# A change to a kernel

A Trainium2 kernel in Tile for eight cores. Each change is traced through the code before it is run; then its result is given, and at the end why.

## The inputs

From the reference program:

~~~python
D_MODEL = 1024
BATCH = 1
SEQ = 1024
DEPTH = 1
MEM_LEN = 256
NORM_EPS = 1e-6
GDN_HEADS = 8
GDN_DK = 128
GDN_DV = 128
GDN_CONV = 4
GDN_CHUNK = 64
DIFF_HEADS = 8
DIFF_DH = 64
DIFF_Q_BLOCK = 128
MEM_HEADS = 4
MEM_DH = 256
N_BRANCH = 3
GDN_W = GDN_HEADS * GDN_DV
GDN_QKV_W = 2 * GDN_HEADS * GDN_DK + GDN_W
DIFF_W = DIFF_HEADS * 2 * DIFF_DH
MEM_W = MEM_HEADS * MEM_DH
IN_SPLITS = (GDN_QKV_W, GDN_HEADS, GDN_HEADS, GDN_W, DIFF_W, DIFF_W, DIFF_W, DIFF_W, MEM_W, MEM_W, N_BRANCH * D_MODEL)
IN_COLS = sum(IN_SPLITS)
kernel_name = "hybrid_gdn_diffattn_memxattn_gated_merge"
_drawn_inputs = setup_float32
def setup_float32(seed: int = 0) -> dict:
    key = jax.random.key(0)
    ks = jax.random.split(key, 20)
    f32 = jnp.float32
    nrm = lambda k, shape, scale: jax.random.normal(k, shape, f32) * scale
    x = nrm(ks[0], (BATCH, SEQ, D_MODEL), 1.0)
    mem = nrm(ks[1], (BATCH, MEM_LEN, D_MODEL), 1.0)
    pre_norm_w = 1.0 + nrm(ks[2], (DEPTH, D_MODEL), 0.02)
    post_norm_w = 1.0 + nrm(ks[3], (DEPTH, D_MODEL), 0.02)
    w_in = nrm(ks[4], (DEPTH, D_MODEL, IN_COLS), D_MODEL ** -0.5)
    gdn_conv_w = nrm(ks[5], (DEPTH, GDN_CONV, GDN_QKV_W), GDN_CONV ** -0.5)
    gdn_a_log = jnp.log(jax.random.uniform(ks[6], (DEPTH, GDN_HEADS), f32, 1.0, 16.0))
    dt = jnp.exp(jax.random.uniform(ks[7], (DEPTH, GDN_HEADS), f32, math.log(1e-3), math.log(1e-1)))
    gdn_dt_bias = dt + jnp.log(-jnp.expm1(-dt))
    gdn_norm_w = 1.0 + nrm(ks[8], (DEPTH, GDN_DV), 0.02)
    diff_lambda = nrm(ks[9], (DEPTH, 4, DIFF_DH), 0.1)
    diff_norm_w = 1.0 + nrm(ks[10], (DEPTH, 2 * DIFF_DH), 0.02)
    mem_norm_w = 1.0 + nrm(ks[11], (DEPTH, D_MODEL), 0.02)
    w_mem_kv = nrm(ks[12], (DEPTH, D_MODEL, 2 * MEM_W), D_MODEL ** -0.5)
    w_br_gdn = nrm(ks[13], (DEPTH, GDN_W, D_MODEL), GDN_W ** -0.5)
    w_br_diff = nrm(ks[14], (DEPTH, DIFF_W, D_MODEL), DIFF_W ** -0.5)
    w_br_mem = nrm(ks[15], (DEPTH, MEM_W, D_MODEL), MEM_W ** -0.5)
    w_out = nrm(ks[16], (DEPTH, D_MODEL, D_MODEL), D_MODEL ** -0.5)
    return {"x": x, "mem": mem, "pre_norm_w": pre_norm_w, "post_norm_w": post_norm_w, "w_in": w_in, "gdn_conv_w": gdn_conv_w, "gdn_a_log": gdn_a_log, "gdn_dt_bias": gdn_dt_bias, "gdn_norm_w": gdn_norm_w, "diff_lambda": diff_lambda, "diff_norm_w": diff_norm_w, "mem_norm_w": mem_norm_w, "w_mem_kv": w_mem_kv, "w_br_gdn": w_br_gdn, "w_br_diff": w_br_diff, "w_br_mem": w_br_mem, "w_out": w_out}
def setup_float32(seed=0):
    import zlib
    import numpy as np
    out = dict(_drawn_inputs(seed))
    spreads = {}
    factors = {'post_norm_w': 4.244,
     'gdn_norm_w': 4.863,
     'diff_lambda': 5.746,
     'diff_norm_w': 5.578,
     'mem_norm_w': 8.0}
    for name, (base, spread) in spreads.items():
        noise = np.random.default_rng([zlib.crc32(name.encode()), seed]).standard_normal(out[name].shape)
        drawn = base * np.exp(spread * noise) if base else spread * noise
        out[name] = __import__('jax').numpy.asarray(drawn.astype(out[name].dtype))
    for name, factor in factors.items():
        out[name] = (out[name] * factor).astype(out[name].dtype)
    return out
def setup_inputs():
    return {k: jnp.asarray(v).astype(jnp.bfloat16) for k, v in setup_float32(0).items()}
~~~

## The kernel

This version passes the check below. Parts that the changes do not touch are left out, as marked.

~~~python
import math
import numpy as np
import ml_dtypes
import concourse.bass as bass
from concourse import mybir
from concourse.libnrt import (
    PhysicalAddress,
    TRN2_NUM_CORES_PER_NODE,
    get_dma_mask_from_physical,
    logical_to_physical_core_id,
)
from concourse.kernels.custom_comms.operand import DstId, remote_transfer
BF = mybir.dt.bfloat16
F32 = mybir.dt.float32
AF = mybir.ActivationFunctionType
ALU = mybir.AluOpType
AX = mybir.AxisListType.X
GROUPS = [list(range(8))]
EPS = 1e-6
def input_shard_spec():
    return {}
def _tables():
    i = np.arange(128)
    cols = [np.eye(128)]
    cols.append(np.where(i[None, :] > i[:, None], -1e30, 0.0))
    cols.append((i[:, None] > i[None, :]).astype(np.float64))
    cols.append((i[None, :] >= i[:, None]).astype(np.float64))
    for b in (2, 4, 8, 16, 32, 64):
        j, n = i[:, None], i[None, :]
        ok = (j // (2 * b) == n // (2 * b)) & (j % (2 * b) < b) & (n % (2 * b) >= b)
        cols.append(-ok.astype(np.float64))
    n, j = i[:, None], i[None, :]
    cols.append(-((j // 2 == n // 2) & (j % 2 == 0) & (n % 2 == 1)).astype(np.float64))
    cb = np.concatenate(cols, axis=1).astype(ml_dtypes.bfloat16)
    u = (i[:, None] <= i[None, :]).astype(np.float32)
# ... lines 36 to 43 left out
def kernel(tc, ins, outs):
    nc = tc.nc
    V, S, G, T = nc.vector, nc.scalar, nc.gpsimd, nc.tensor
    SP = nc.sync
    x = ins["x"]
    w_in = ins["w_in"]
    out = outs[0]
    pid = nc.partition_id()
    cb_np, u_np, bias_np = _tables()
    cb_d = nc.inline_tensor(cb_np, name="cb_tab")
    u_d = nc.inline_tensor(u_np, name="u_tab")
    bias_d = nc.inline_tensor(bias_np, name="bias_tab")
    with (
        tc.sbuf_pool(name="wb", bufs=7) as wb,
        tc.sbuf_pool(name="cst", bufs=1) as cst,
        tc.sbuf_pool(name="tp", bufs=12) as tp,
        tc.sbuf_pool(name="f4", bufs=2) as f4p,
        tc.sbuf_pool(name="wk1", bufs=1) as wk1,
        tc.sbuf_pool(name="m4", bufs=2) as m4,
        tc.sbuf_pool(name="up", bufs=3) as up,
        tc.sbuf_pool(name="wk", bufs=2) as wk,
        tc.psum_pool(name="g", bufs=3) as g_pool,
        tc.psum_pool(name="pj", bufs=2) as pj_pool,
        tc.psum_pool(name="sc", bufs=1) as sc_pool,
        tc.psum_pool(name="sm", bufs=1) as sm_pool,
    ):
        def wtile(name):
            return wb.tile([128, 8, 512], BF, name=name, tag="wbig")
        def c2k(name, shape=[128, 8, 128], dt=BF):
            return cst.tile(shape, dt, name=name)
        def t2k(name):
            return tp.tile([128, 8, 128], BF, name=name, tag="t")
        def u2k(name, shape=[128, 8, 128]):
            return up.tile(shape, BF, name=name, tag="u")
        def f4(name, shape=[128, 8, 128], dt=F32):
            return f4p.tile(shape, dt, name=name, tag="f4")
        def pj(name="pjt"):
            return pj_pool.tile([128, 512], F32, name=name, tag="pj")
        def gt(name, shape=[128, 4, 128], dt=F32):
            return g_pool.tile(shape, dt, name=name, tag="g")
        def sct(name):
            return sc_pool.tile([128, 1024], F32, name=name, tag="sc")
        def smt(name, shape=[128, 8, 128]):
            return sm_pool.tile(shape, BF, name=name, tag="sm")
        def small(name, n=8, dt=F32):
            return cst.tile([128, n], dt, name=name)
        f2 = lambda t: t[:].rearrange("p a b -> p (a b)")
        flat = lambda ap: ap.rearrange("p a b -> p (a b)")
        flip = [0]
        def evac(o, i):
            flip[0] ^= 1
            if flip[0]:
                S.copy(o, i)
            else:
                V.tensor_copy(o, i)
        cb = cst.tile([128, 11, 128], BF, name="cb")
        ident, causal, strictL, upI = cb[:, 0, :], cb[:, 1, :], cb[:, 2, :], cb[:, 3, :]
        one_t = cst.tile([128, 1], BF, name="one_t")
# ... lines 102 to 106 left out
        xts = [wb.tile([128, 4, 1024], BF, name=f"xt{a}", tag="wbig") for a in range(2)]
        hT = cst.tile([128, 8, 1024], BF, name="hT")
        xr = x[0].rearrange("(t p) d -> p t d", p=128)
        wT3 = wb.tile([128, 3, 8, 128], BF, name="wT3", tag="wbig")
        wDK = wb.tile([128, 2, 8, 128], BF, name="wDK", tag="wbig")
        wR = wb.tile([128, 8, 384], BF, name="wR", tag="wbig")
        wTn = lambda n_: wT3[:, n_, :, :] if n_ < 3 else wDK[:, n_ - 3, :, :]
        prowA = cst.tile([8, 128], BF, name="prowA")
        prowB = cst.tile([12, 128], BF, name="prowB")
        prowC = cst.tile([10, 128], BF, name="prowC")
# ... lines 117 to 121 left out
        wab = cst.tile([128, 8, 16], BF, name="wab")
        u32 = cst.tile([128, 128], F32, name="u32")
        lamb = cst.tile([128, 2, 2, 64], BF, name="lamb")
        def load_x(a):
            SP.dma_start(xts[a // 2][:, 2 * (a % 2) : 2 * (a % 2) + 2, :], xr[:, 2 * a : 2 * a + 2, :])
        def load_w(dst, base, mult, width, eng=SP):
            eng.dma_start(
                dst,
                w_in[0, :, bass.ds(pid * mult + base, width)].rearrange("(k p) c -> p k c", p=128),
            )
        load_x(0)
        SP.dma_start(cb[:, 0, :], cb_d[:, 0:128])
        SP.dma_start(prowA[:], ins["pre_norm_w"][0].rearrange("(k p) -> k p", p=128))
        load_x(1)
        load_w(wTn(1), 1024, 128, 128)
        load_x(2)
        load_x(3)
        for n_ in range(3):
            SP.dma_start(
                prowB[4 * n_ : 4 * n_ + 4, :], ins["gdn_conv_w"][0, :, bass.ds(pid * 128 + 1024 * n_, 128)]
            )
        load_w(wTn(0), 0, 128, 128)
        load_w(wTn(2), 2048, 128, 128)
        SP.dma_start(wab[:], w_in[0, :, 3072:3088].rearrange("(k p) c -> p k c", p=128))
        SP.dma_start(adb[:, 0:1], ins["gdn_a_log"][0, bass.ds(pid, 1)].partition_broadcast(128))
        SP.dma_start(adb[:, 1:2], ins["gdn_dt_bias"][0, bass.ds(pid, 1)].partition_broadcast(128))
        SP.dma_start(u32[:], u_d[:, :])
        SP.dma_start(cb[:, 1:11, :], cb_d[:, 128:1408].rearrange("p (a b) -> p a b", b=128))
        load_w(wTn(3), 4112, 128, 128)
        load_w(wTn(4), 5136, 128, 128)
        load_w(wR[:, :, 0:128], 3088, 128, 128)
        load_w(wR[:, :, 128:256], 7184, 128, 128)
        load_w(wR[:, :, 256:384], 6160, 128, 128)
        SP.dma_start(prowC[0:8, :], ins["mem_norm_w"][0].rearrange("(k p) -> k p", p=128))
        SP.dma_start(prowC[8:9, :], ins["gdn_norm_w"][0].unsqueeze(0))
        SP.dma_start(prowC[9:10, :], ins["diff_norm_w"][0].unsqueeze(0))
        SP.dma_start(lamb[:], ins["diff_lambda"][0].rearrange("(a b) d -> a b d", a=2).partition_broadcast(128))
        kA = c2k("kA")
        qA = c2k("qA")
        kB = c2k("kB")
        qB = c2k("qB")
        bsl = bias_d[bass.ds(pid, 1), 0, :, :].rearrange("a r s -> (a r) s")
        SP.dma_start(f2(kA)[64:128, :], bsl)
        SP.dma_start(f2(kB)[0:64, :], bsl)
        SP.dma_start(f2(qA)[64:128, :], bias_d[8, 1, :, :])
        SP.dma_start(f2(qB)[0:64, :], bias_d[8, 1, :, :])
        memt = m4.tile([128, 2, 1024], BF, name="memt", tag="m4")
        SP.dma_start(memt[:], ins["mem"][0].rearrange("(t p) d -> p t d", p=128))
        hid = pid // 2
        par = pid % 2
        wkv = wtile("wkv")
        wkvd = ins["w_mem_kv"][0].rearrange("(k p) c -> p k c", p=128)
        SP.dma_start(wkv[:, :, 0:256], wkvd[:, :, bass.ds(hid * 256, 256)])
        SP.dma_start(wkv[:, :, 256:512], wkvd[:, :, bass.ds(hid * 256 + 1024, 256)])
        wmq = wtile("wmq")
        wir = w_in[0].rearrange("(k p) c -> p k c", p=128)
        SP.dma_start(wmq[:, :, 0:256], wir[:, :, bass.ds(hid * 256 + 8208, 256)])
        SP.dma_start(wmq[:, :, 256:512], wir[:, :, bass.ds(hid * 256 + 9232, 256)])
        hsel = cst.tile([128, 8, 512], BF, name="hsel")
        mhalf = small("mhalf", 8)
        V.memset(mhalf[:], -0.5)
        def rsqrt(dst, src, n):
            G.tensor_tensor(dst, src, mhalf[:, 0:n], ALU.pow)
        rcv = {key: c2k(f"rcv_{key}") for key in ("gdn", "diff", "mem")}
        oT_gdn = c2k("oT_gdn")
        y = c2k("y")
        fo = c2k("fo")
        oT_diff = c2k("oT_diff")
        Zt = {1: rcv["gdn"], 2: oT_gdn, 3: y, 4: fo, 5: oT_diff}
        def columns(dst, rows, n):
            pt = smt("ptc", [128, 128])
            T.transpose(pt[:, 0:n], rows[:], ident[0:n, 0:n])
            V.tensor_copy(dst[:], pt[:, 0:n])
        ss = small("ss", 8)
        m2 = small("m2", 8)
        rs = small("rs", 8)
        rs5 = small("rs5", 8)
        Rb = cst.tile([128, 1024], BF, name="Rb")
        pre = []
        for n_ in range(3):
            p_ = tp.tile([128, 1028], BF, name=f"pre{n_}", tag="t")
            V.memset(p_[:, 0:4], 0.0)
            pre.append(p_)
        def rows(pr):
            return xts[pr // 2][:, 2 * (pr % 2) : 2 * (pr % 2) + 2, :]
        def square(pr, st):
            if st:
                junk = wk.tile([128, 1024], BF, name="junkd", tag="pd")
            else:
                junk = wk1.tile([128, 1024], BF, name="junk", tag="junk")
            xv = rows(pr)[:, st, :]
            c = 2 * pr + st
            if st:
                V.scalar_tensor_tensor(junk[:], xv, 1.0, xv, ALU.mult, ALU.mult, accum_out=ss[:, c : c + 1])
            else:
                S.activation(junk[:], xv, AF.Square, accum_out=ss[:, c : c + 1])
        def turn(pr):
            pts = []
            for kh in range(2):
                pt = gt("pt", [128, 4, 256], BF)
                for kk_ in range(4):
                    k = 4 * kh + kk_
                    for st in range(2):
                        T.transpose(
                            pt[:, kk_, st * 128 : st * 128 + 128], rows(pr)[:, st, k * 128 : (k + 1) * 128], ident
                        )
                pts.append(pt)
            return pts
        def turned(pr, pts):
            cols = slice(pr * 256, pr * 256 + 256)
            V.tensor_tensor(
                hT[:, 0:4, cols], pts[0][:], prew[:, 0:4].unsqueeze(2).to_broadcast([128, 4, 256]), ALU.mult
            )
            for kk_ in range(4):
                S.activation(hT[:, 4 + kk_, cols], pts[1][:, kk_, :], AF.Copy, scale=prew[:, 4 + kk_ : 5 + kk_])
        def rstd(hf):
            sl = slice(4 * hf, 4 * hf + 4)
            V.tensor_scalar(m2[:, sl], ss[:, sl], 1.0 / 1024, EPS, ALU.mult, ALU.add)
            rsqrt(rs[:, sl], m2[:, sl], 4)
        def spread(hf):
            dg = wk.tile([128, 4, 128], BF, name="dg", tag="dg")
            for st in range(4):
                V.tensor_scalar(dg[:, st, :], ident, rs[:, 4 * hf + st : 4 * hf + st + 1], None, ALU.mult)
            rp = sct("rp")
            T.matmul(rp[:, 0:512], onesb, flat(dg[:]), start=True, stop=True)
            S.copy(Rb[:, hf * 512 : hf * 512 + 512], rp[:, 0:512])
        def project(n_, half, ps, ks):
            for k in ks:
                T.matmul(ps[:], wTn(n_)[:, k, :], hT[:, k, half * 512 : half * 512 + 512], start=k == 0, stop=k == 7)
        def projected(n_, half, ps):
            V.tensor_tensor(
                pre[n_][:, 4 + half * 512 : 4 + half * 512 + 512], ps[:], Rb[:, half * 512 : half * 512 + 512], ALU.mult
            )
# ... lines 255 to 261 left out
        A = t2k("A")
        X = t2k("X")
        XT = t2k("XT")
# ... lines 265 to 268 left out
        def silu2(dst, ps):
            th = wk.tile([128, 512], BF, name="cth", tag="cth")
            S.activation(th[:], ps, AF.Tanh, scale=0.5)
            V.scalar_tensor_tensor(dst, th[:], 1.0, ps, ALU.add, ALU.mult)
        def conv_mm(n_, hf):
            cps = gt("cps")
            for c in range(4):
                o = 1 + (4 * hf + c) * 128
                for t in range(4):
                    T.matmul(cps[:, c, :], pre[n_][:, o + t : o + t + 128], diag[:, 4 * n_ + t, :], start=t == 0, stop=t == 3)
            return cps
        def conv_rows(n_, hf, dst):
            cps = conv_mm(n_, hf)
            silu2(flat(dst[:, 4 * hf : 4 * hf + 4, :]), flat(cps[:]))
        bc4 = lambda ap: ap.unsqueeze(2).to_broadcast([128, 4, 128])
        halves = [(hf, slice(4 * hf, 4 * hf + 4)) for hf in range(2)]
        def norm_k(hf):
            cs = slice(4 * hf, 4 * hf + 4)
            V.tensor_tensor(sq[:, cs, :], s2k[:, cs, :], s2k[:, cs, :], ALU.mult)
            V.tensor_reduce(ssq[:, cs], sq[:, cs, :], AX, ALU.add)
            V.tensor_scalar(rr[:, cs], ssq[:, cs], 4 * EPS, None, ALU.add)
            rsqrt(rr[:, cs], rr[:, cs], 4)
        def scaled_k(hf):
            for c in range(4 * hf, 4 * hf + 4):
                V.tensor_scalar(kn[:, c, :], s2k[:, c, :], rr[:, c : c + 1], None, ALU.mult)
        EG = t2k("EG")
# ... lines 295 to 298 left out
        E = t2k("E")
        EL = t2k("EL")
        EU = t2k("EU")
        def spread_g(hf):
            Gb = gt("Gb")
            for c in range(4):
                T.matmul(Gb[:, c, :], g[:, 4 * hf + c : 4 * hf + c + 1].to_broadcast([128, 128]), u32[:], start=True, stop=True)
            return Gb
        def decay(hf, Gb):
            cs = slice(4 * hf, 4 * hf + 4)
            V.tensor_tensor(aD[:, cs, :], Gb[:], Gc[:, cs].unsqueeze(2).to_broadcast([128, 4, 128]), ALU.subtract)
            V.tensor_tensor(kdl[:, cs], Gb[:, :, 127], Gc[:, cs], ALU.subtract)
            S.activation(EG[:, cs, :], Gb[:], AF.Exp)
            S.activation(gl[:, cs], Gb[:, :, 127], AF.Exp)
            V.scalar_tensor_tensor(flat(aD[:, cs, :]), flat(aD[:, cs, :]), -1.0, flat(aD[:, cs, :]), ALU.mult, ALU.max)
            S.activation(E[:, cs, :], aD[:, cs, :], AF.Exp, scale=-1.0)
            G.tensor_tensor(EL[:, cs, :], E[:, cs, :], strictL.unsqueeze(1).to_broadcast([128, 4, 128]), ALU.mult)
        def turn_k(hf, cs):
            pt = gt("pt2", [128, 4, 128], BF)
            for c in range(4):
                T.transpose(pt[:, c, :], kn[:, 4 * hf + c, :], ident)
            S.copy(kT[:, cs, :], pt[:])
        def pair_k(hf, cs):
            kk = gt("kk")
            for c in range(4):
                T.matmul(kk[:, c, :], kT[:, 4 * hf + c, :], kT[:, 4 * hf + c, :], start=True, stop=True)
            for c in range(4):
                ci = 4 * hf + c
                V.scalar_tensor_tensor(A[:, ci, :], kk[:, c, :], beta[:, ci : ci + 1], EL[:, ci, :], ALU.mult, ALU.mult)
            V.tensor_tensor(X[:, cs, :], A[:, cs, :], neg1.unsqueeze(1).to_broadcast([128, 4, 128]), ALU.mult)
            V.tensor_tensor(X[:, cs, :], X[:, cs, :], ident.unsqueeze(1).to_broadcast([128, 4, 128]), ALU.add)
        def turn_x(hf, cs):
            pt = gt("pt3", [128, 4, 128], BF)
            for c in range(4):
                T.transpose(pt[:, c, :], X[:, 4 * hf + c, :], ident)
            return S.copy(XT[:, cs, :], pt[:])
        ET = mybir.EngineType
        with tc.manual_schedule(engines={ET.PE, ET.DVE, ET.Activation}):
            columns(prew, prowA, 8)
            square(0, 0)
# ... lines 339 to 345 left out
            turned(2, p2)
            k0 = pj()
            project(1, 0, k0, range(4))
            p3 = turn(3)
# ... lines 350 to 354 left out
            square(2, 1)
            q0 = pj()
            project(0, 0, q0, range(8))
            projected(1, 0, k0)
# ... lines 359 to 361 left out
            projected(0, 0, q0)
            v0 = pj()
            project(2, 0, v0, range(8))
            abp = gt("abp")
# ... lines 366 to 373 left out
        diag = cst.tile([128, 12, 128], BF, name="diag")
# ... lines 375 to 383 left out
        zz = cst.tile([128, 8, 256], BF, name="zz")
        zs, dzs = zz[:, :, 0:128], zz[:, :, 128:256]
        vd = c2k("vd")
        def qk(n_, half):
            da, db, sc_ = ((qA, qB, 0.125), (kA, kB, 1.0))[n_ - 3]
            ps = pj()
            for k in range(8):
                T.matmul(ps[:], wTn(n_)[:, k, :], hT[:, k, half * 512 : half * 512 + 512], start=k == 0, stop=k == 7)
            hs_ = slice(half * 512, half * 512 + 512)
            V.scalar_tensor_tensor(f2(da)[0:64, hs_], ps[0:64, :], sc_, Rb[0:64, hs_], ALU.mult, ALU.mult)
            V.scalar_tensor_tensor(f2(db)[64:128, hs_], ps[64:128, :], sc_, Rb[64:128, hs_], ALU.mult, ALU.mult)
        def dv(st2):
            ps = pj()
            for s4 in range(4):
                st = 4 * st2 + s4
                for k in range(8):
                    T.matmul(ps[:, s4 * 128 : s4 * 128 + 128], hT[:, k, st * 128 : (st + 1) * 128], wR[:, k, 256:384], start=k == 0, stop=k == 7)
            for s4 in range(4):
                st = 4 * st2 + s4
                S.mul(vd[:, st, :], ps[:, s4 * 128 : s4 * 128 + 128], rs[:, st : st + 1])
        ab = cst.tile([128, 8, 2], F32, name="ab")
# ... lines 405 to 407 left out
        def select(eng, k):
            eng.tensor_tensor(
                hsel[:, k, :].rearrange("p (r j) -> p r j", r=8),
                hT[:, k, :].rearrange("p (r j) -> p r j", r=8)[:, :, bass.ds(par * 64, 64)],
                Rb[:].rearrange("p (r j) -> p r j", r=8)[:, :, bass.ds(par * 64, 64)],
                ALU.mult,
            )
        def mem_square(st):
            junk = wk1.tile([128, 1024], BF, name="junk", tag="junk")
            S.activation(junk[:], memt[:, st, :], AF.Square, accum_out=ms[:, st : st + 1])
        eal, Gc, eG, be = small("eal", 1), small("Gc"), small("eG"), small("be")
        S.activation(eal[:], alog, AF.Exp)
        with tc.manual_schedule(engines={ET.PE, ET.DVE, ET.Activation, ET.Pool}):
            V.tensor_tensor(
                ab[:].unsqueeze(3),
                abp[:, 0, :].rearrange("p (s t h) -> p s t h", t=2, h=8)[:, :, :, bass.ds(pid, 1)],
                rs[:].unsqueeze(2).unsqueeze(3).to_broadcast([128, 8, 2, 1]),
                ALU.mult,
# ... lines 426 to 433 left out
            for k in range(5):
                select(G, k)
            k1 = pj()
            project(1, 1, k1, range(8))
            V.scalar_tensor_tensor(sp[:], am[:], 0.0, ln[:], ALU.max, ALU.add)
# ... lines 439 to 448 left out
            norm_k(0)
            mem_square(0)
            q1 = pj()
            project(0, 1, q1, range(8))
            projected(0, 1, q1)
            decay(1, Gbs[1])
            scaled_k(0)
            S.activation(kds[:], kdl[:], AF.Exp)
            cps1 = conv_mm(1, 1)
            v1 = pj()
            project(2, 1, v1, range(8))
            projected(2, 1, v1)
            silu2(flat(s2k[:, 4:8, :]), flat(cps1[:]))
            norm_k(1)
            turn_k(0, halves[0][1])
            mem_square(1)
            qk(3, 0)
            pair_k(0, halves[0][1])
            dv(0)
            scaled_k(1)
            V.tensor_scalar(ms[:], ms[:], 1.0 / 1024, EPS, ALU.mult, ALU.add)
            rsqrt(ms[:], ms[:], 2)
            for hf, cs in halves:
                pool_mark = G.tensor_tensor(
                    EU[:, cs, :], E[:, cs, :], upI.unsqueeze(1).to_broadcast([128, 4, 128]), ALU.mult
                )
            turn_k(1, halves[1][1])
            turn_x(0, halves[0][1])
            qk(3, 1)
            pair_k(1, halves[1][1])
            dv(1)
            act_mark = turn_x(1, halves[1][1])
        for l in range(1, 6):
            G.memset(f2(Zt[l]), 0.0)
        columns(mgd, prowC, 10)
        sqq = t2k("sqq")
        qdT = t2k("qdT")
        wq = small("wq")
        dgl = t2k("dgl")
        def scale_k(hf):
            cs = slice(4 * hf, 4 * hf + 4)
            G.tensor_tensor(vbk[:, cs, 128:256], kn[:, cs, :], bc4(be[:, cs]), ALU.mult)
            G.tensor_tensor(kd[:, cs, :], kn[:, cs, :], bc4(kds[:, cs]), ALU.mult)
            G.tensor_tensor(dgl[:, cs, :], ident.unsqueeze(1).to_broadcast([128, 4, 128]), bc4(gl[:, cs]), ALU.mult)
        def do_v(hf):
            cs = slice(4 * hf, 4 * hf + 4)
            conv_rows(2, hf, s2v)
            G.tensor_tensor(vbk[:, cs, 0:128], s2v[:, cs, :], bc4(bq[:, cs]), ALU.mult)
        def do_q(hf):
            cs = slice(4 * hf, 4 * hf + 4)
            ps = gt("qps")
            for t in range(4):
                T.matmul(flat(ps[:]), diag[:, t, :], pre[0][:, 1 + hf * 512 + t : 1 + hf * 512 + t + 512], start=t == 0, stop=t == 3)
            silu2(flat(qT[:, cs, :]), flat(ps[:]))
            G.tensor_tensor(sqq[:, cs, :], qT[:, cs, :], qT[:, cs, :], ALU.mult)
            G.tensor_tensor(qdT[:, cs, :], qT[:, cs, :], EG[:, cs, :], ALU.mult)
        def do_aq(hf):
            cs = slice(4 * hf, 4 * hf + 4)
            kq = gt("kq")
            for c in range(4):
                T.matmul(kq[:, c, :], kT[:, 4 * hf + c, :], qT[:, 4 * hf + c, :], start=True, stop=True)
            V.tensor_tensor(AqT[:, cs, :], kq[:], EU[:, cs, :], ALU.mult)
            qn2 = gt("qn2")
            for c in range(4):
                T.matmul(qn2[:, 0, c : c + 1], sqq[:, 4 * hf + c, :], ones, start=True, stop=True)
            V.tensor_scalar(wq[:, cs], qn2[:, 0, 0:4], 128.0 * EPS, 4.0 * EPS * 128.0 * EPS, ALU.mult, ALU.add)
        with tc.issue_after(pool_mark.ins):
            scale_k(0)
            scale_k(1)
        between = {1: (do_v, 0), 2: (do_v, 1), 3: (do_q, 0), 4: (do_q, 1), 5: (do_aq, 0), 6: (do_aq, 1)}
        def colsel(ap, b, part):
            return ap.rearrange("p (m t b) -> p m t b", t=2, b=b)[:, :, part, :]
        def colsel4(ap, b, part):
            return ap.rearrange("p c (m t b) -> p c m t b", t=2, b=b)[:, :, :, part, :]
        for l in range(1, 7):
# ... lines 524 to 528 left out
            Z = Zt[l] if l < 6 else t2k("Z6")
# ... lines 530 to 540 left out
            if l < 6:
                for hf, cs in halves:
                    xp = gt("xp", [128, 4, 64])
                    for c in range(4):
                        xv = colsel(X[:, 4 * hf + c, :], b, 0)
                        T.matmul(packed1(xp[:, c, :]), Z[:, 4 * hf + c, :], xv, start=True, stop=False)
                        T.matmul(packed1(xp[:, c, :]), ident, xv, start=False, stop=True)
                    S.copy(colsel4(X[:, cs, :], b, 0), packed(xp[:]))
            fn, arg = between[l]
            fn(arg)
        uw = f4("uw", [128, 8, 256], BF)
        MT = t2k("MT")
        PT = t2k("PT")
        for hf in range(2):
            for c2 in range(2):
                ps = gt("uwp", [128, 2, 256])
                for cc in range(2):
                    c = 4 * hf + 2 * c2 + cc
                    T.matmul(ps[:, cc, :], XT[:, c, :], vbk[:, c, :], start=True, stop=True)
                evac(uw[:, 4 * hf + 2 * c2 : 4 * hf + 2 * c2 + 2, :], ps[:])
        for hf in range(2):
# ... lines 562 to 576 left out
        def step(c):
            ps = gt("sps")
            T.matmul(ps[:, 0, :], kd[:, c, :], uw[:, c, 0:128], start=True, stop=False)
            T.matmul(ps[:, 0, :], MT[:, c, :], St[:, c, :], start=False, stop=True)
            V.tensor_copy(St[:, c + 1, :], ps[:, 0, :])
        for c in range(7):
            step(c)
        hs = small("hs")
        oraw = t2k("oraw")
        for hf, cs in halves:
            ops = gt("ops")
            for c in range(4):
                ci = 4 * hf + c
                T.matmul(ops[:, c, :], AqT[:, ci, :], uw[:, ci, 0:128], start=True, stop=False)
                T.matmul(ops[:, c, :], PT[:, ci, :], St[:, ci, :], start=False, stop=True)
            S.copy(oraw[:, cs, :], ops[:])
            for c in range(4):
                ci = 4 * hf + c
                junk = wk.tile([128, 128], BF, name="jo", tag="jo")
                V.scalar_tensor_tensor(
                    junk[:], oraw[:, ci, :], 1.0, oraw[:, ci, :], ALU.mult, ALU.mult, accum_out=hs[:, ci : ci + 1]
                )
        V.scalar_tensor_tensor(hs[:], hs[:], 1.0 / 128, wq[:], ALU.mult, ALU.add)
        V.tensor_tensor(hs[:], hs[:], m2[:], ALU.mult)
        rsqrt(hs[:], hs[:], 8)
        N = TRN2_NUM_CORES_PER_NODE
        phys = [[logical_to_physical_core_id(lg, nd, trn_type="TRN2") for lg in range(N)] for nd in range(4)]
        def a2a(src, name):
            dst = rcv[name]
            with tc.collective(replica_groups=GROUPS, shared_outs=[dst[:]], sems=1, stream=name) as cc:
                (recv,) = cc.sems
                for arm in tc.SwitchCoreId([mybir.EngineType.Pool], n=4 * N):
                    lg = arm.logical
                    me = lg % 8
                    table = phys[arm.node_id_4]
                    peers = []
                    for r in range(8):
                        to = table[lg - me + r]
                        mask = get_dma_mask_from_physical(int(arm) % N, to)
                        peers.append((bin(mask).count("1"), r, to, mask))
                    taken = 0
                    transfers = []
                    for _, r, to, mask in sorted(peers):
                        free = [e for e in range(16) if (mask & ~taken) >> e & 1][:2]
                        assert len(free) == 2
                        mine = sum(1 << e for e in free)
                        taken |= mine
                        pa = PhysicalAddress.from_phys(to)
                        transfers.append(
                            remote_transfer(
                                dst_ids=[DstId(rid=pa.rid, pnc=pa.pnc)],
                                dma_engine_mask=mine,
                                remote_sem=recv.sem,
                                src=src[:, r, :],
                                dst=dst[:, me, :],
                            )
                        )
                    cc.remote_dma_fused(transfers)
                cc.wait_inc(recv, 16, acquire=[dst[:]])
        hown = c2k("hown")
        V.tensor_tensor(
            hown[:],
            hT[:, :, bass.ds(pid * 128, 128)],
            Rb[:, bass.ds(pid * 128, 128)].unsqueeze(1).to_broadcast([128, 8, 128]),
            ALU.mult,
        )
        def wload(src, name):
            r = []
            for hh in range(2):
                t = wtile(f"{name}{hh}")
                SP.dma_start(t[:], src[:, :, hh * 512 : hh * 512 + 512])
                r.append(t)
            return r
        wg = [wload(wir[:, :, 10256 + 1024 * b : 10256 + 1024 * (b + 1)], f"wg{b}") for b in range(3)]
# ... lines 651 to 655 left out
        wo = [wtile("wo0"), hsel]
        SP.dma_start(wo[0][:], wor[:, :, 0:512])
        pw = cst.tile([128, 1024], BF, name="pw")
        SP.dma_start(pw[:], ins["post_norm_w"][0].partition_broadcast(128))
        thg = cst.tile([128, 3, 8, 128], BF, name="thg")
        def gate(b, q4):
            ps = pj()
            for dd in range(4):
                for k in range(8):
# ... lines 665 to 668 left out
                        start=k == 0,
                        stop=k == 7,
                    )
            S.activation(
                thg[:, b, q4 * 4 : q4 * 4 + 4, :], ps[:].rearrange("p (a b) -> p a b", a=4), AF.Tanh, scale=0.5
            )
        qk(4, 0)
        gate(0, 0)
        qk(4, 1)
        gate(0, 1)
        with tc.high_priority(offset=-4000):
            for k in range(5, 8):
                select(V, k)
            dgm = wk.tile([128, 4, 128], BF, name="dgm", tag="dg")
            for st in range(2):
                V.tensor_scalar(dgm[:, st, :], ident, ms[:, st : st + 1], None, ALU.mult)
            mT = m4.tile([128, 8, 256], BF, name="mT", tag="m4")
            for k2 in range(4):
                pt = pj("ptm")
                for kk_ in range(2):
                    k = 2 * k2 + kk_
                    for st in range(2):
                        T.matmul(pt[:, kk_ * 256 + st * 128 : kk_ * 256 + st * 128 + 128], memt[:, st, k * 128 : (k + 1) * 128], dgm[:, st, :], start=True, stop=True)
                for kk_ in range(2):
                    k = 2 * k2 + kk_
                    S.activation(mT[:, k, :], pt[:, kk_ * 256 : kk_ * 256 + 256], AF.Copy, scale=mnw[:, k : k + 1])
            mkT = cst.tile([128, 2, 256], BF, name="mkT")
            mv = cst.tile([128, 2, 256], BF, name="mv")
            for d in range(2):
                ps = pj()
                for k in range(8):
                    T.matmul(ps[:, 0:256], wkv[:, k, d * 128 : d * 128 + 128], mT[:, k, :], start=k == 0, stop=k == 7)
                S.copy(mkT[:, d, :], ps[:, 0:256])
                ps = pj()
                for k in range(8):
                    T.matmul(ps[:, 0:256], mT[:, k, d * 128 : d * 128 + 128], wkv[:, k, 256:512], start=k == 0, stop=k == 7)
                S.copy(mv[:, d, :], ps[:, 0:256])
            mqT = u2k("mqT", [128, 2, 512])
            mzs = u2k("mzs", [128, 2, 512])
            for d in range(4):
                ps = pj()
                for k in range(8):
                    T.matmul(ps[:], wmq[:, k, d * 128 : d * 128 + 128], hsel[:, k, :], start=k == 0, stop=k == 7)
                if d < 2:
                    S.mul(mqT[:, d, :], ps[:], 1.0 / 16)
                else:
                    th = wk.tile([128, 512], BF, name="mth", tag="mth")
                    S.activation(th[:], ps[:], AF.Tanh, scale=0.5)
                    V.scalar_tensor_tensor(mzs[:, d - 2, :], th[:], 1.0, ps[:], ALU.add, ALU.mult)
        lp = cst.tile([128, 2, 64], F32, name="lp")
        V.tensor_tensor(lp[:], lamb[:, :, 0, :], lamb[:, :, 1, :], ALU.mult)
        ls = small("ls", 2)
        V.tensor_reduce(ls[:], lp[:], AX, ALU.add)
        le = small("le", 2)
        S.activation(le[:], ls[:], AF.Exp)
        nlam = small("nlam", 1)
        V.tensor_tensor(nlam[:], le[:, 1:2], le[:, 0:1], ALU.subtract)
        lam_init = 0.8 - 0.6 * math.exp(-0.3 * 0)
        V.tensor_scalar(nlam[:], nlam[:], -lam_init, None, ALU.add)
        od = c2k("od")
        sums = cst.tile([128, 2, 8], F32, name="sums")
        hd = small("hd")
        for i in range(8):
            nk = (i + 1) * 128
            mx = wk.tile([128, 2], F32, name="mx", tag="mx")
            ps_ = []
            def scores(dst, qq, kk_):
                for c0 in range(0, nk, 512):
                    c1 = min(nk, c0 + 512)
                    last = c1 == nk
                    T.matmul(dst[:, c0:c1], qq[:, i, :], f2(kk_)[:, c0:c1], start=True, stop=not last)
                    if last:
                        T.matmul(dst[:, nk - 128 : nk], ident, causal, start=False, stop=True)
            if i < 4:
                sc = sct("sc")
# ... lines 744 to 746 left out
            for m, (qq, kk_) in enumerate(((qA, kA), (qB, kB))):
# ... lines 748 to 754 left out
                p_ = wk.tile([128, 1024], BF, name=f"p{m}", tag=f"p{m}")
                S.activation(p_[:, 0:nk], scv, AF.Exp, bias=mx[:, m : m + 1], accum_out=sums[:, m, i : i + 1])
                ps_.append(p_)
            cf = wk.tile([128, 1], F32, name="cf", tag="cf")
            rc = wk.tile([128, 1], F32, name="rc", tag="rc")
            V.reciprocal(rc[:], sums[:, 1, i : i + 1])
            V.tensor_scalar(cf[:], rc[:], sums[:, 0, i : i + 1], nlam[:, 0:1], ALU.mult, ALU.mult)
            pd = wk.tile([128, 1024], BF, name="pd", tag="pd")
# ... lines 763 to 766 left out
            pT = wk.tile([128, 8, 128], BF, name="pT", tag="pT")
            S.copy(pT[:, 0 : i + 1, :], pt[:, 0 : i + 1, :])
            po = sm_pool.tile([128, 512], F32, name="po", tag="sm")
            for kb in range(i + 1):
                T.matmul(po[:, 0:128], pT[:, kb, :], vd[:, kb, :], start=kb == 0, stop=kb == i)
            S.copy(od[:, i, :], po[:, 0:128])
            sqd = wk.tile([128, 128], BF, name="sqd", tag="sqd")
            V.scalar_tensor_tensor(sqd[:], od[:, i, :], 1.0, od[:, i, :], ALU.mult, ALU.mult, accum_out=hd[:, i : i + 1])
        def zdz(st2):
            ps = pj()
            for s4 in range(2):
                st = 2 * st2 + s4
                for k in range(8):
                    T.matmul(ps[:, s4 * 256 : s4 * 256 + 256], hT[:, k, st * 128 : (st + 1) * 128], wR[:, k, 0:256], start=k == 0, stop=k == 7)
            th = wk.tile([128, 512], BF, name="th", tag="cth")
            for s4 in range(2):
                st = 2 * st2 + s4
                S.activation(th[:, s4 * 256 : s4 * 256 + 256], ps[:, s4 * 256 : s4 * 256 + 256], AF.Tanh, scale=rs5[:, st : st + 1])
            V.scalar_tensor_tensor(flat(zz[:, 2 * st2 : 2 * st2 + 2, :]), th[:], 1.0, ps[:], ALU.add, ALU.mult)
        for st2 in range(4):
            zdz(st2)
        gate(1, 0)
        gate(1, 1)
        def mem_scores():
            pmT = u2k("pmT", [128, 2, 512])
            mx = small("mxm", 4)
            sm4 = small("smm", 4)
            pm = tp.tile([128, 4, 256], BF, name="pm", tag="t")
            for s2 in range(2):
                sc3 = gt("scm", [128, 2, 256])
                for s1 in range(2):
                    st = 2 * s2 + s1
                    for d in range(2):
                        T.matmul(sc3[:, s1, :], mqT[:, d, st * 128 : st * 128 + 128], mkT[:, d, :], start=d == 0, stop=d == 1)
                V.tensor_reduce(mx[:, 2 * s2 : 2 * s2 + 2], sc3[:], AX, ALU.max, negate=True)
                for s1 in range(2):
                    st = 2 * s2 + s1
                    S.activation(pm[:, st, :], sc3[:, s1, :], AF.Exp, bias=mx[:, st : st + 1], accum_out=sm4[:, st : st + 1])
                V.reciprocal(sm4[:, 2 * s2 : 2 * s2 + 2], sm4[:, 2 * s2 : 2 * s2 + 2])
                for s1 in range(2):
                    st = 2 * s2 + s1
                    V.tensor_scalar(pm[:, st, :], pm[:, st, :], sm4[:, st : st + 1], 0.5, ALU.mult, ALU.mult)
            for s2 in range(2):
                pt = gt("pt7", [128, 2, 256], BF)
                for s1 in range(2):
                    st = 2 * s2 + s1
                    for d in range(2):
                        T.transpose(pt[:, d, s1 * 128 : s1 * 128 + 128], pm[:, st, d * 128 : d * 128 + 128], ident)
                S.copy(pmT[:, :, s2 * 256 : s2 * 256 + 256], pt[:])
            return pmT
        oTm = c2k("oTm")
        def mem_out(pmT):
            for d in range(2):
                ps = gt("pv")
                for mb in range(2):
                    T.matmul(flat(ps[:]), mv[:, mb, d * 128 : d * 128 + 128], pmT[:, mb, :], start=mb == 0, stop=mb == 1)
                V.tensor_tensor(
                    oTm[:, :, d * 64 : d * 64 + 64],
                    flat(ps[:]).rearrange("p (r j) -> p r j", r=8),
                    mzs[:, d, :].rearrange("p (r j) -> p r j", r=8),
                    ALU.mult,
                )
        mem_out(mem_scores())
        a2a(oTm, "mem")
        SP.dma_start(hsel[:], wor[:, :, 512:1024])
        on = t2k("on")
        for ci in range(8):
            V.scalar_tensor_tensor(on[:, ci, :], oraw[:, ci, :], hs[:, ci : ci + 1], zs[:, ci, :], ALU.mult, ALU.mult)
        for hf, cs in halves:
            pt = gt("pt4", [128, 4, 128], BF)
            for c in range(4):
                T.transpose(pt[:, c, :], on[:, 4 * hf + c, :], ident)
            V.tensor_scalar(oT_gdn[:, cs, :], pt[:], gnw, 0.5, ALU.mult, ALU.mult)
        a2a(oT_gdn, "gdn")
        s0sq = small("s0sq")
        ond = wk.tile([128, 8, 128], BF, name="ond", tag="pd")
        for lo, hi in ((0, 6), (6, 8)):
            cc_ = slice(lo, hi)
            V.tensor_tensor(s0sq[:, cc_], sums[:, 0, cc_], sums[:, 0, cc_], ALU.mult)
            V.tensor_scalar(s0sq[:, cc_], s0sq[:, cc_], EPS, None, ALU.mult)
            V.scalar_tensor_tensor(hd[:, cc_], hd[:, cc_], 1.0 / 128, s0sq[:, cc_], ALU.mult, ALU.add)
            V.tensor_tensor(hd[:, cc_], hd[:, cc_], m2[:, cc_], ALU.mult)
# ... lines 849 to 855 left out
        a2a(oT_diff, "diff")
        SP.dma_start(f2(fo), x[0, bass.ds(pid * 128, 128), :])
        gate(2, 0)
        gate(2, 1)
        for n_, (key, gi) in enumerate((("mem", 2), ("gdn", 0), ("diff", 1))):
            for q4 in range(2):
                ps = pj()
                for dd in range(4):
                    d = q4 * 4 + dd
# ... lines 865 to 877 left out
                if n_ == 0:
                    V.scalar_tensor_tensor(flat(y[:, qs, :]), flat(thg[:, gi, qs, :]), 1.0, ps[:], ALU.add, ALU.mult)
                else:
                    tmp = wk.tile([128, 512], BF, name="ytmp", tag="mth")
                    V.scalar_tensor_tensor(tmp[:], flat(thg[:, gi, qs, :]), 1.0, ps[:], ALU.add, ALU.mult)
                    V.tensor_tensor(flat(y[:, qs, :]), flat(y[:, qs, :]), tmp[:], ALU.add)
        fs = small("fs", 4)
        fin = m4.tile([128, 1024], F32, name="fin", tag="m4")
        fof = f2(fo)
        pofs = [gt("po_out"), gt("po_out2")]
        for half in range(2):
            hsl = slice(half * 512, half * 512 + 512)
            for d in range(8):
                T.matmul(flat(pofs[half][:]), y[:, d, :], wo[half][:, d, :], start=d == 0, stop=d == 7)
            junk = wk1.tile([128, 1024], BF, name="junk", tag="junk")
            S.activation(junk[:, 0:512], flat(pofs[half][:]), AF.Square, accum_out=fs[:, half : half + 1])
            V.tensor_tensor(fin[:, hsl], flat(pofs[half][:]), pw[:, hsl], ALU.mult)
            if half == 0:
                V.tensor_scalar(fs[:, 0:1], fs[:, 0:1], 1.0 / 1024, 4 * EPS, ALU.mult, ALU.add)
        V.tensor_scalar(fs[:, 2:3], fs[:, 1:2], 1.0 / 1024, fs[:, 0:1], ALU.mult, ALU.add)
        rsqrt(fs[:, 3:4], fs[:, 2:3], 1)
        for half in range(2):
            hsl = slice(half * 512, half * 512 + 512)
            V.scalar_tensor_tensor(fof[:, hsl], fin[:, hsl], fs[:, 3:4], fof[:, hsl], ALU.mult, ALU.add)
        with tc.collective(replica_groups=GROUPS, shared_outs=[hT[:]], sems=2) as cc:
            for arm in tc.SwitchCoreId([mybir.EngineType.Pool], n=4 * N):
                lg = arm.logical
                table = phys[arm.node_id_4]
                dst = table[lg - lg % 8]
                to = PhysicalAddress.from_phys(dst)
                for half in range(2):
                    cc.remote_dma(
                        hT[:, lg % 8, half * 512 : half * 512 + 512],
                        fof[:, half * 512 : half * 512 + 512],
                        remote_sem=cc.sems[half],
                        pid=to.pnc,
                        routing_id=to.rid,
                        dma_engine_mask=get_dma_mask_from_physical(int(arm) % 128, dst),
                    )
                if lg % 8 == 0:
                    total = sum(bin(get_dma_mask_from_physical(table[lg + r], dst)).count("1") for r in range(8))
                    for half in range(2):
                        cc.wait_inc(cc.sems[half], total, acquire=[hT[:, :, half * 512 : half * 512 + 512]])
        outr = out[0].rearrange("(r p) f -> p r f", p=128)
        SP.dma_start(outr[:, :, 0:512], hT[:, :, 0:512])
        S.dma_start(outr[:, :, 512:1024], hT[:, :, 512:1024])
~~~

## The check

Each version is built for the chip and then run in the instruction-level simulator with its race detector on. The run must end, and the outputs must be finite and agree with the reference within bounds. A version can fail by a data race, a semaphore race, a deadlock, NaN or inf, wrong values, a read of memory that it has not written, or a refusal by the build. The simulator fills memory that was never written with NaN and refuses most reads of bytes that still belong to an earlier tile. Tile gives a tile its slot at its first write; tiles of one tag take their slots in the order in which the code first writes them, while other ready work may be reordered; a deadlock over slots is found when the kernel is built.

## Change 1, to the kernel above

~~~diff
--- before.py
+++ after.py
@@ -171,8 +171,8 @@
         par = pid % 2
         wkv = wtile("wkv")
         wkvd = ins["w_mem_kv"][0].rearrange("(k p) c -> p k c", p=128)
-        SP.dma_start(wkv[:, :, 0:256], wkvd[:, :, bass.ds(hid * 256, 256)])
-        SP.dma_start(wkv[:, :, 256:512], wkvd[:, :, bass.ds(hid * 256 + 1024, 256)])
+        SP.dma_start(wkv[:, :, 0:128], wkvd[:, :, bass.ds(pid * 128, 128)])
+        SP.dma_start(wkv[:, :, 128:256], wkvd[:, :, bass.ds(pid * 128 + 1024, 128)])
         wmq = wtile("wmq")
         wir = w_in[0].rearrange("(k p) c -> p k c", p=128)
         SP.dma_start(wmq[:, :, 0:256], wir[:, :, bass.ds(hid * 256 + 8208, 256)])
@@ -472,9 +472,9 @@
                 pool_mark = G.tensor_tensor(
                     EU[:, cs, :], E[:, cs, :], upI.unsqueeze(1).to_broadcast([128, 4, 128]), ALU.mult
                 )
+            qk(3, 1)
             turn_k(1, halves[1][1])
             turn_x(0, halves[0][1])
-            qk(3, 1)
             pair_k(1, halves[1][1])
             dv(1)
             act_mark = turn_x(1, halves[1][1])
@@ -601,6 +601,37 @@
         rsqrt(hs[:], hs[:], 8)
         N = TRN2_NUM_CORES_PER_NODE
         phys = [[logical_to_physical_core_id(lg, nd, trn_type="TRN2") for lg in range(N)] for nd in range(4)]
+        def share_pair(src, dst, name):
+            with tc.collective(replica_groups=GROUPS, shared_outs=[dst[:]], sems=1, stream=name) as cc:
+                (recv,) = cc.sems
+                for arm in tc.SwitchCoreId([mybir.EngineType.Pool], n=4 * N):
+                    lg = arm.logical
+                    me = lg % 8
+                    table = phys[arm.node_id_4]
+                    peers = []
+                    for r in (me, me ^ 1):
+                        to = table[lg - me + r]
+                        mask = get_dma_mask_from_physical(int(arm) % N, to)
+                        peers.append((bin(mask).count("1"), r, to, mask))
+                    taken = 0
+                    transfers = []
+                    for _, r, to, mask in sorted(peers):
+                        free = [e for e in range(16) if (mask & ~taken) >> e & 1][:2]
+                        assert len(free) == 2
+                        mine = sum(1 << e for e in free)
+                        taken |= mine
+                        pa = PhysicalAddress.from_phys(to)
+                        transfers.append(
+                            remote_transfer(
+                                dst_ids=[DstId(rid=pa.rid, pnc=pa.pnc)],
+                                dma_engine_mask=mine,
+                                remote_sem=recv.sem,
+                                src=src[:],
+                                dst=dst[:, me % 2, :],
+                            )
+                        )
+                    cc.remote_dma_fused(transfers)
+                cc.wait_inc(recv, 4, acquire=[dst[:]])
         def a2a(src, name):
             dst = rcv[name]
             with tc.collective(replica_groups=GROUPS, shared_outs=[dst[:]], sems=1, stream=name) as cc:
@@ -692,17 +723,22 @@
                 for kk_ in range(2):
                     k = 2 * k2 + kk_
                     S.activation(mT[:, k, :], pt[:, kk_ * 256 : kk_ * 256 + 256], AF.Copy, scale=mnw[:, k : k + 1])
-            mkT = cst.tile([128, 2, 256], BF, name="mkT")
-            mv = cst.tile([128, 2, 256], BF, name="mv")
-            for d in range(2):
-                ps = pj()
+            kvs = cst.tile([128, 512], BF, name="kvs")
+            kvx = cst.tile([128, 2, 512], BF, name="kvx")
+            ps = pj()
+            for k in range(8):
+                T.matmul(ps[:, 0:256], wkv[:, k, 0:128], mT[:, k, :], start=k == 0, stop=k == 7)
+            for mb in range(2):
                 for k in range(8):
-                    T.matmul(ps[:, 0:256], wkv[:, k, d * 128 : d * 128 + 128], mT[:, k, :], start=k == 0, stop=k == 7)
-                S.copy(mkT[:, d, :], ps[:, 0:256])
-                ps = pj()
-                for k in range(8):
-                    T.matmul(ps[:, 0:256], mT[:, k, d * 128 : d * 128 + 128], wkv[:, k, 256:512], start=k == 0, stop=k == 7)
-                S.copy(mv[:, d, :], ps[:, 0:256])
+                    T.matmul(
+                        ps[:, 256 + mb * 128 : 384 + mb * 128],
+                        mT[:, k, mb * 128 : mb * 128 + 128],
+                        wkv[:, k, 128:256],
+                        start=k == 0,
+                        stop=k == 7,
+                    )
+            S.copy(kvs[:], ps[:])
+            share_pair(kvs, kvx, "kv")
             mqT = u2k("mqT", [128, 2, 512])
             mzs = u2k("mzs", [128, 2, 512])
             for d in range(4):
@@ -797,7 +833,7 @@
                 for s1 in range(2):
                     st = 2 * s2 + s1
                     for d in range(2):
-                        T.matmul(sc3[:, s1, :], mqT[:, d, st * 128 : st * 128 + 128], mkT[:, d, :], start=d == 0, stop=d == 1)
+                        T.matmul(sc3[:, s1, :], mqT[:, d, st * 128 : st * 128 + 128], kvx[:, d, 0:256], start=d == 0, stop=d == 1)
                 V.tensor_reduce(mx[:, 2 * s2 : 2 * s2 + 2], sc3[:], AX, ALU.max, negate=True)
                 for s1 in range(2):
                     st = 2 * s2 + s1
@@ -819,7 +855,7 @@
             for d in range(2):
                 ps = gt("pv")
                 for mb in range(2):
-                    T.matmul(flat(ps[:]), mv[:, mb, d * 128 : d * 128 + 128], pmT[:, mb, :], start=mb == 0, stop=mb == 1)
+                    T.matmul(flat(ps[:]), kvx[:, d, 256 + mb * 128 : 384 + mb * 128], pmT[:, mb, :], start=mb == 0, stop=mb == 1)
                 V.tensor_tensor(
                     oTm[:, :, d * 64 : d * 64 + 64],
                     flat(ps[:]).rearrange("p (r j) -> p r j", r=8),
~~~

### Trace

1. Hunks in order.
 - `wkv` loads: two 128-column loads into columns 0:256 of an unchanged `wbig` tile.
 - `qk(3, 1)`: moved ahead of `turn_k(1)` and `turn_x(0)` in the manual schedule (tags `pj`, `g`).
 - `share_pair`: new collective with one semaphore and stream "kv", issued from Pool.
 - `mkT` and `mv` (1024 B each per partition) go. `kvs` [128,512] and `kvx` [128,2,512] BF come in `cst`. Four `pj` tiles become one.
 - `mem_scores` and `mem_out` read `kvx`.

2. Do the weight columns match? With `pid = 2*hid + par`, `pid * 128 = hid*256 + par*128`. Core 0 takes K columns 0:128 and core 1 takes 128:256. Core 7 (hid 3, par 1) takes 896:1024. The V base adds 1024, so core 7 ends at 2048, the width `2 * MEM_W`. Each core thus holds d-block `par` of its head. Both source and destination are [128,8,128].

3. Is any unwritten part of `wkv` read? The new matmuls read `wkv[:, k, 0:128]` and `wkv[:, k, 128:256]`, both loaded. Columns 256:512 stay unwritten, but the only printed reader of them was the removed V loop.

4. PSUM layout. `ps = pj()` is 512 fp32, one 2 KiB bank. K fills columns 0:256 with eight matmuls, k=0 starting and k=7 stopping. V mb=0 fills 256:384 and mb=1 fills 384:512. Does the start of the second group damage the first? The Trainium skill's PSUM page says the first matmul clears written-bits over the whole bank, not the data. Group one has finished accumulating by then, since matmuls on TensorE run in program order. The groups are sequential on disjoint columns, and nothing returns to an earlier one. `S.copy(kvs[:], ps[:])` then reads 512 columns that are all written, on an engine allowed to read PSUM.

5. Operand orientation. K uses stationary [k-rows,128 dims] and moving [k-rows,256 memories], giving [128 dims,256], as `mkT[:, d, :]` did. V uses stationary `mT[:, k, mb*128...]`, giving [128 memories,128 dims] at `256 + mb*128`. `mem_out` needs memory block `mb` and dim block `d`. It reads `kvx[:, d, 256 + mb*128 : 384 + mb*128]`: for d=0, mb=0 columns 256:384; for d=1, mb=1 columns 384:512 of the odd core's block. The old operand was `mv[:, mb, d*128...]`, which has the same contents. `mem_scores` reads `kvx[:, d, 0:256]`, equal to the old `mkT[:, d, :]`.

6. Exchange addressing. Core `me` sends `src[:]` to itself and to `me ^ 1`, at `dst[:, me % 2, :]`. Core 4 receives block 0 from itself and block 1 from core 5; core 5 receives the same two. Both [128,512] blocks are filled, and shapes agree. `table[lg - me + r]` stays within the group of eight, so the peer is the head's partner.

7. Semaphore count. Each transfer's mask holds two engines. The existing `a2a` waits for 16 from eight senders, hence 2 per transfer. Here two senders make 4, and `wait_inc(recv, 4` matches exactly. Can other traffic meet this wait? Its semaphore is the collective's own `cc.sems`, and no other printed line increments it. An early partner send into `kvx` is covered by `shared_outs=[dst[:]]` in the group collective; `kvx` also has no earlier user or tag sharer.

8. Engine choice: can the assert fail? The first peer takes two engines of its mask, and the second takes two from its own remainder. The mask values are not printed. `a2a` places all eight peers, including these two, on disjoint engine pairs, so the two masks jointly allow it; the greedy choice here has only two engines taken ahead of its second pick. No printed line shows a shortage.

9. Ordering of data. `kvs` is written by ScalarE and read by the remote DMA, an operand Tile tracks. It is never rewritten, so a DMA still reading it is safe. `acquire=[dst[:]]` makes the wait the point after which TensorE may read all of `kvx`; the first reader is `scm` in `mem_scores`.

10. Deadlock across cores? Pool issues sends before its `wait_inc`. All cores run the same order, and `kvs` rests on the `ms` rsqrt, which was placed on Pool earlier in the manual block. While Pool waits, its partner needs only its own send. No printed producer of `kvs` follows that wait. `N` and `phys` are defined before the call, and `me` is a Python integer in each arm.

11. `qk(3, 1)` moved. `pj` order remains `qk(3,0)`, `dv(0)`, `qk(3,1)`, `dv(1)`. With two slots, `qk(3,1)` can take the slot of `qk(3,0)`, freed by two VectorE reads that stand earlier on VectorE. It does not depend on `turn_k(1)`. Tag `g` keeps its order: `turn_k(1)`, `turn_x(0)`, `pair_k(1)`. So neither tag gains a cycle. The `hT`, `Rb` and `wTn(3)` operands are the same ones that `qk` needed in its old place.

12. `pj` for K and V in the memory block falls from four tiles to one, followed by the four `mqT`/`mzs` tiles. The single release is `S.copy(kvs[:], ps[:])`, before the collective, so no `pj` slot waits on remote data.

13. Space: `cst` grows by 3072 - 2048 = 1024 B. A printed sum before the change: `wb` 57344; `cst` about 80900; `tp` 12 × 2056 = 24672; `f4` 8192; `wk1` 2048; `m4` 8192; `up` 6144; `wk` 23744. That is about 211200 B, and about 212300 B after, against 208 KiB = 212992 B, which the SBUF page gives as approximate. Is there room for the tiles declared in omitted lines? Those lines (small statistics, `adb`, `prew` and others) are not printed, and rounding of the 2056-byte slot adds up to 288 B. The total cannot be formed, so overflow is neither shown nor excluded; this is the main remaining risk.

14. Weighing. Columns, layout, the count of 4 and the bank all agree. The riskiest new access is TensorE's read of the partner's block in `kvx`, closed by `cc.wait_inc(recv, 4, acquire=[dst[:]])`. The printed lines show no fault, and SBUF space, left with little slack, is the principal doubt. The forecast is a pass, with a build refusal as the alternative.

Verdict before the run: it passes the check (chance of passing: 62 in 100).

### Result

The version was refused by the build.

~~~text
ValueError: Not enough space for pool "wk" with 23.1875 kb per partition, max_allocated=0 in MemoryType.SB. There was 22.78125 kb per partition left
Pool allocated at kernel.py:73
~~~

## Trying a fix

Pool "wk" needs 23.1875 kb per partition and 22.78125 kb was left, so 0.40625 kb, or 416 B, is missing. Its own 23744 B are unchanged; "cst", opened earlier, grew. There `kvx` (2048 B) takes exactly the room of `mkT` and `mv` (1024 B each), and `kvs = cst.tile([128, 512], BF, name="kvs")` adds 1024 B on top. Step 13 counted this growth but left the overflow open. That line set off the refusal. A repair has to free at least 416 B. `kvs` is staging that lives from one copy to one send, so it can borrow the "junk" slot of `wk1`, 2048 B wide. Its printed users are the squares before this block and the last `AF.Square`. Unlike a tag in steady use, this makes no printed neighbour wait for the send. No other tile was added.

~~~diff
--- before.py
+++ after.py
@@ -724,5 +724,5 @@
                     k = 2 * k2 + kk_
                     S.activation(mT[:, k, :], pt[:, kk_ * 256 : kk_ * 256 + 256], AF.Copy, scale=mnw[:, k : k + 1])
-            kvs = cst.tile([128, 512], BF, name="kvs")
+            kvs = wk1.tile([128, 512], BF, name="kvs", tag="junk")
             kvx = cst.tile([128, 2, 512], BF, name="kvx")
             ps = pj()
~~~

"cst" returns to its size before the change and "junk" keeps its 2048 B, so every pool should fit as in the passing kernel. The slot has one buffer: `kvs` waits for `mem_square(1)`, and the final square waits for the send, which precedes it anyway. No cycle between cores follows. What remains is what the refusal hid: the two-transfer collective, its count of 4, and the moved `qk(3, 1)`. These look sound, so a pass is likely. Chance of passing: 82 in 100.

The patched version passed the check.

The run confirms that the space is enough and that the collective, its count of 4 and the moved `qk(3, 1)` pass together; none was tested alone, nor on a chip. The patch cures the fault and keeps the whole change. "No printed neighbour wait for the send" is too wide: the last `AF.Square` shares the slot and waits, as the forecast says. Tag `mth`, with [128, 512] BF slots, is another place of the right size.

## Why change 1 failed

The rule, from the message, is that a pool must fit in what the earlier allocations leave. The pool it names did not grow; `cst`, a `bufs=1` pool allocated before it, grew by 1024 B. Before the change 23328 + 1024 = 24352 B were left for the 23744 B of `wk`. That spare of 608 B protected the passing kernel, and the net growth exceeds it.

On a chip. The build refuses this version, so no program exists and nothing reaches a chip.

The trace in hindsight. Step 13 named the risk, and step 14 kept it as the principal doubt, but neither settled it: "The total cannot be formed, so overflow is neither shown nor excluded". Its net growth of 1024 B and its 23744 B for `wk` are right. The latter figure holds only if `mx`, `cf` and `rc` are rounded up to 32 B, yet the same step left `tp` at 2056 B and set the rounding aside. With 2080 B slots, `tp` is 24960 B and the printed tiles total about 212544 B. Against the 212992 B the step used, about 448 B remain.

The printed code uses `ssq`, `rr`, `kdl`, `gl`, `kds`, `beta`, `bq`, `g`, `sp`, `am`, `ln`, `prew`, `mgd`, `adb` and `ms`, whose tiles are not in that sum. If these 15 are separate `cst` tiles, as is likely, at 32 B or more each they need at least 480 B.

Step 10 also errs: "While Pool waits" is false, since `cc.wait_inc` by default holds no engine; it orders later accesses of `kvx`. The patched version's pass bears out the column, layout and count steps together.

To carry over. When a change makes any pool larger in a kernel that nearly fills SBUF, total every pool with 32-byte rounding and count small tiles that are used but not in the sum. A net growth of 1024 B can exceed the spare, and the error may name a pool that did not grow.
